# A change to a kernel

A Trainium2 kernel in Tile. Each change is traced through the code before it is run; then its result is given, and at the end why.

## The inputs

From the reference program:

~~~python
D_MODEL = 1024
BATCH = 1
SEQ = 128
DEPTH = 1
DEC_BATCH = 1
DEC_SEQ = 2048
PAST_LEN = 128
GRID_W = 64
W_BR = 512
N_BRANCH = 3
H_A = 4
DK = 128
DV = 128
CONV_K = 3
DELTA_CHUNK = 64
G_B = 4
CH_B = W_BR // G_B
CHUNK_B = 128
G_C = 4
CH_C = W_BR // G_C
N_IN = 3 * W_BR + 4 * H_A + 6 * W_BR + N_BRANCH * D_MODEL
EPS = 1e-6
kernel_name = 'hybrid_delta_sgu_fourier_flow_step'
_drawn_inputs = setup_inputs
def setup_inputs(seed: int = 0) -> dict:
    key = jax.random.key(seed)
    ks = jax.random.split(key, 24)
    nrm = lambda k, s: jax.random.normal(k, s, jnp.float32)
    dt = jnp.exp(jax.random.uniform(ks[8], (DEPTH, 2, H_A), jnp.float32) * (np.log(0.1) - np.log(0.001)) + np.log(0.001))
    return {
        'x_prompt': nrm(ks[0], (BATCH, SEQ, D_MODEL)),
        'x_sample': nrm(ks[1], (DEC_BATCH, DEC_SEQ, D_MODEL)),
        'state_delta': 0.5 * nrm(ks[2], (DEC_BATCH, DEPTH, 2, H_A, DK, DV)),
        'c': nrm(ks[3], (DEC_BATCH, D_MODEL)),
        'c_ctx': nrm(ks[4], (D_MODEL,)),
        'ln_g': 1.0 + 0.05 * nrm(ks[5], (DEPTH, D_MODEL)),
        'w_ada': 0.5 * D_MODEL ** -0.5 * nrm(ks[6], (DEPTH, D_MODEL, 3 * D_MODEL)),
        'b_ada': 0.02 * nrm(ks[7], (DEPTH, 3 * D_MODEL)),
        'w_in': D_MODEL ** -0.5 * nrm(ks[9], (DEPTH, D_MODEL, N_IN)),
        'conv_w': CONV_K ** -0.5 * nrm(ks[10], (DEPTH, CONV_K, 3 * W_BR)),
        'a_log': jnp.log(jax.random.uniform(ks[11], (DEPTH, 2, H_A), jnp.float32, 1.0, 16.0)),
        'dt_bias': dt + jnp.log(-jnp.expm1(-dt)),
        'o_norm_g': 1.0 + 0.05 * nrm(ks[12], (DEPTH, DV)),
        'sgu_norm_g': 1.0 + 0.05 * nrm(ks[13], (DEPTH, W_BR)),
        'w_spatial': CHUNK_B ** -0.5 * nrm(ks[14], (DEPTH, G_B, CHUNK_B, CHUNK_B)),
        'b_spatial': 1.0 + 0.02 * nrm(ks[15], (DEPTH, G_B, CHUNK_B)),
        'w_branch': W_BR ** -0.5 * nrm(ks[16], (DEPTH, N_BRANCH, W_BR, D_MODEL)),
        'w_out': D_MODEL ** -0.5 * nrm(ks[17], (DEPTH, D_MODEL, D_MODEL)),
        'final_g': 1.0 + 0.05 * nrm(ks[18], (D_MODEL,)),
    }
def setup_inputs(seed=0):
    import zlib
    import numpy as np
    out = dict(_drawn_inputs(seed))
    spreads = {}
    factors = {'state_delta': 4.312, 'o_norm_g': 8.0, 'sgu_norm_g': 8.0, 'b_spatial': 8.0}
    for name, (base, spread) in spreads.items():
        noise = np.random.default_rng([zlib.crc32(name.encode()), seed]).standard_normal(out[name].shape)
        drawn = base * np.exp(spread * noise) if base else spread * noise
        out[name] = __import__('jax').numpy.asarray(drawn.astype(out[name].dtype))
    for name, factor in factors.items():
        out[name] = (out[name] * factor).astype(out[name].dtype)
    return out
~~~

## The kernel

This version passes the check below. Parts that the changes do not touch are left out, as marked.

~~~python
import math
from contextlib import ExitStack
import numpy as np
import concourse.bass as bass
import concourse.tile as tile
from concourse import mybir
from concourse._compat import with_exitstack
F32 = mybir.dt.float32
F16 = mybir.dt.float16
I32 = mybir.dt.int32
BF16 = mybir.dt.bfloat16
AF = mybir.ActivationFunctionType
# ... lines 13 to 15 left out
AX = mybir.AxisListType
P = 128
D = 1024
KT = 8
NS = 2048
NP = 128
NTOK = NS + NP
NCH = NTOK // P
H = 4
WB = 512
# ... lines 26 to 29 left out
XB = 4
AD = (0, 2, 4, 6)
CQ = 545
FS = 4096.0
# ... lines 34 to 47 left out
def _const_array():
# ... lines 49 to 64 left out
    out["bm"] = (b32[:, None] == np.arange(4)[None, :]) * 1.0
# ... lines 66 to 71 left out
    d2 = np.zeros((P, 64, 2))
    for r in range(2):
        d2[r * 64:(r + 1) * 64, :, r] = f
    out["dft2"] = d2.reshape(P, P)
    ang = 2 * np.pi * (i[:, None] * i[None, :] % P) / P
    C128, S128 = np.cos(ang) / math.sqrt(P), np.sin(ang) / math.sqrt(P)
# ... lines 78 to 82 left out
    C32, S32 = np.cos(ang) / math.sqrt(32), np.sin(ang) / math.sqrt(32)
# ... lines 84 to 93 left out
    return np.ascontiguousarray(np.concatenate([out[n_] for n_, _ in _CONSTS], 1).astype(np.float32))
# ... lines 95 to 97 left out
def hybrid_flow_kernel(ctx: ExitStack, tc: tile.TileContext, x_prompt, x_sample, state_delta, c, c_ctx, ln_g, w_ada,
                       b_ada, w_in, conv_w, a_log, dt_bias, o_norm_g, sgu_norm_g, w_spatial, b_spatial, w_branch,
                       w_out, final_g, consts, y_prompt, y_sample, new_state, dbg=None):
    nc = tc.nc
    V, A, G, PE, SY = nc.vector, nc.scalar, nc.gpsimd, nc.tensor, nc.sync
    uid, rot = [0], [0]
    def nm(s):
        uid[0] += 1
        return f"{s}_{uid[0]}"
    def pool(stack, name, bufs, **kw):
        return stack.enter_context(tc.tile_pool(name=name, bufs=bufs, **kw))
    def sb(pl, shape, tag, dt=F32, bufs=None):
        kw = {} if bufs is None else {"bufs": bufs}
        return pl.tile(list(shape), dt, tag=tag, name=nm(tag), **kw)
    cp = pool(ctx, "cp", 1)
    xnp = pool(ctx, "xnp", 1)
    wp = pool(ctx, "wp", 2)
    drp = pool(ctx, "drp", 1, space=DRAM)
    ps_mm = pool(ctx, "ps_mm", 3, space=PSUM)
# ... lines 117 to 119 left out
    ep = pool(ctx, "ep", 2)
# ... lines 121 to 125 left out
    def dram(name, shape, dt=F32):
        return drp.tile(list(shape), dt, tag=name, name=name)
    cs_ = ExitStack()
    csp = pool(cs_, "csp", 1, side="right")
    cst = sb(csp, [P, _CF], "cst")
    SY.dma_start(cst, consts[:, 0:_CF])
    K = {n_: cst[:, a:b] for n_, (a, b) in _COFF.items() if b <= _CF}
    ident, ones = K["ident"], K["ones"]
    ones16 = sb(cp, [P, P], "ones16", BF16)
    G.memset(ones16, 1.0)
    mhalf = sb(cp, [P, 1], "mhalf")
# ... lines 137 to 142 stand in the diff
    def scales(ss, pl, tag):
        ps = bank(ps_x, [P, 1])
        sb16 = sb(pl, [P, 1], tag + "b", BF16)
        V.tensor_copy(sb16, ss)
        mm(ps, ones16, sb16)
        t = sb(pl, [P, 4], tag)
        V.tensor_copy(t[:, 0:1], ps)
        h = t[:, 3:4].bitcast(I32)
        V.tensor_scalar(h, t[:, 0:1].bitcast(I32), 24, None, ALU.logical_shift_right)
        V.tensor_scalar(t[:, 1:2].bitcast(I32), h, -8388608.0, 204.0 * 8388608, ALU.mult, ALU.add)
        V.tensor_scalar(t[:, 2:3].bitcast(I32), h, 8388608.0, 50.0 * 8388608, ALU.mult, ALU.add)
        return t[:, 1:2], t[:, 2:3]
    def load_w(src, nkt, cols=P, hi=None, lo=None, tag="w", bufs=5):
        return convert(read_w(src, nkt, cols, tag), nkt, cols, hi, lo, tag, bufs)
    def read_w(src, nkt, cols=P, tag="w"):
        st = sb(wp, [P, nkt, cols], "wst" if cols == P else tag + "st", bufs=2 if cols == P else 1)
        SY.dma_start(st, src.rearrange("(k p) c -> p k c", p=P))
        return st
    def converting(w, st, nkt, cols=P, hi=None, lo=None, tag="w", bufs=5):
        wpool = bwp[0] if tag == "b" else wp
        if tag == "v":
            hi, lo = [t[:, vfilled[0]] for t in v4]
            vfilled[0] += 1
        w.hi = sb(wpool, [P, nkt, cols], tag + "hi", F16, bufs=bufs) if hi is None else hi
        w.lo = sb(wpool, [P, nkt, cols], tag + "lo", F16, bufs=bufs) if lo is None else lo
        ss = sb(wp, [P, 1], "wss", bufs=4)
        A.activation(w.lo, st, AF.Square, accum_out=ss)
        yield
        s, inv = scales(ss, wp, "wsc")
# ... lines 172 to 174 left out
        A.activation(w.hi, st, AF.Copy, scale=s)
        V.scalar_tensor_tensor(w.lo, st, s, w.hi, ALU.mult, ALU.subtract)
    def convert(st, nkt, *args, **kw):
        w = _W()
        for _ in converting(w, st, nkt, *args, **kw):
            pass
        return w
    xh = sb(xnp, [P, KT, NTOK], "xh", F16)
    xl = sb(xnp, [P, KT, NTOK], "xl", F16)
    def gemm_T(ps, w, c0, rh, rl, nkt=KT, start=True, stop=True):
        for k in range(nkt):
            mm(ps, w.hi[:, k, c0:c0 + P], rh[:, k, :], start and k == 0, False)
            mm(ps, w.hi[:, k, c0:c0 + P], rl[:, k, :], False, False)
            mm(ps, w.lo[:, k, c0:c0 + P], rh[:, k, :], False, stop and k == nkt - 1)
    def gemm_N(ps, lh, ll, w, c0, n, nkt=KT):
        for k in range(nkt):
            mm(ps, lh[:, k, :], w.hi[:, k, c0:c0 + n], k == 0, False)
            mm(ps, lh[:, k, :], w.lo[:, k, c0:c0 + n], False, False)
            mm(ps, ll[:, k, :], w.hi[:, k, c0:c0 + n], False, k == nkt - 1)
# ... lines 194 to 205 left out
    v4, vfilled = [], [0]
    wdone, wnext, wread, wlate, bwp, wsteps = [], [0], [], [0], [], []
    def read_next():
        if len(wread) < min(len(wdone) + 2, len(wlist)):
            src, nkt, tag, bufs = wlist[len(wread)]
            wread.append(read_w(src, nkt))
# ... lines 212 to 220 left out
    def fetch(upto):
        while len(wdone) < min(upto, len(wlist)):
            src, nkt, tag, bufs = wlist[len(wdone)]
# ... lines 224 to 242 left out
    class Pace:
# ... lines 244 to 247 left out
        def tick(self, us):
            weight_step()
            self.acc += us
# ... lines 251 to 260 left out
    p0p = pool(p0, "p0p", 2)
    prc = sb(p0p, [16, P], "prc", bufs=1)
    SY.dma_start(prc[0:8, :], c.rearrange("o (k p) -> (o k) p", p=P))
    SY.dma_start(prc[8:16, :], c_ctx.rearrange("(k p) -> k p", p=P))
    pp = bank(ps_x, [P, 2, KT])
    PE.transpose(pp.rearrange("p g k -> p (g k)"), prc, ident[:16, :16])
    sc = sb(cp, [P, 2, KT], "sc")
    A.activation(sc, pp, AF.Sigmoid)
# ... lines 269 to 275 stand in the diff
        SY.dma_start(prm[8:44, :], conv_w[0].rearrange("t (k p) -> (t k) p", p=P))
        SY.dma_start(prm[44:48, :], sgu_norm_g.rearrange("o (k p) -> (o k) p", p=P))
        SY.dma_start(prm[48:49, :], o_norm_g)
        SY.dma_start(prm[49:65, :], b_ada[0, 0:2 * D].rearrange("(k p) -> k p", p=P))
        pp = bank(ps_x, [P, NPRM])
        PE.transpose(pp, prm, ident[:NPRM, :NPRM])
        V.tensor_copy(pc, pp)
    convw = lambda j, ct: pc[:, 8 + j * 12 + ct:8 + j * 12 + ct + 1]
# ... lines 284 to 286 left out
    G.memset(sel, 0.0)
    for g in range(2):
        G.memset(sel[:, g, g:g + 1], 1.0)
    def ada_sum(acc, st, ks, fresh=True):
        for g in range(2):
            for i, k in enumerate(ks):
                if i == 0 and fresh:
                    V.tensor_scalar(acc[:, g, :], st[:, i, :], scT[:, k, g:g + 1], None, ALU.mult)
                else:
                    V.scalar_tensor_tensor(acc[:, g, :], st[:, i, :], scT[:, k, g:g + 1], acc[:, g, :], ALU.mult, ALU.add)
    pa = bank(ps_x, [P, 16, 2])
    xts = {}
    def load_x(t0, tn):
        xt = sb(p0p, [P, tn // P, D], "xt")
        SY.dma_start(xt, xrows(t0, tn).rearrange("(j p) d -> p j d", p=P))
        xts[t0] = xt
    for blk in range(8):
# ... lines 304 to 306 left out
        ps = bank(ps_d, [2, 256])
        for k0 in range(0, KT, 4):
            st = sb(p0p, [P, 4, 256], "ast", bufs=8)
            last_ada = SY.dma_start(st, w_ada_[k0 * P:(k0 + 4) * P, blk * 256:(blk + 1) * 256].rearrange("(k p) c -> p k c", p=P))
            if k0 and blk in AD:
                acc = sb(p0p, [P, 2, 256], "aacc")
                ada_sum(acc, st, range(k0, k0 + 4))
                for g in range(2):
                    mm(ps, sel[:, g, :], acc[:, g, :], False, g == 1)
                continue
            for k in range(4):
                mm(ps, scT[:, k0 + k, :], st[:, k, :], k0 + k == 0, k0 + k == KT - 1)
        adr = sb(p0p, [2, 256], "adr")
# ... lines 320 to 324 left out
    with tc.high_priority():
        spread = lambda a, b: pc[:, a:b].rearrange("p (k o) -> p k o", o=1).to_broadcast([P, KT, 2])
        V.tensor_tensor(sh, pa[:, 0:8, :], spread(49, 57), ALU.add)
        V.tensor_tensor(ms, pa[:, 8:16, :], spread(57, 65), ALU.add)
        V.scalar_tensor_tensor(ms, ms, 1.0, spread(0, 8), ALU.add, ALU.mult)
        bnd = sb(cp, [P, 2, 2 * KT], "bnd")
        bss = sb(cp, [P, 3], "bss")
        A.activation(bnd[:, 0, :], ms.rearrange("p k g -> p (k g)"), AF.Square, scale=math.sqrt(2.0 * D), accum_out=bss[:, 0:1])
        A.activation(bnd[:, 1, :], sh.rearrange("p k g -> p (k g)"), AF.Square, scale=math.sqrt(2.0), accum_out=bss[:, 1:2])
        V.tensor_add(bss[:, 2:3], bss[:, 0:1], bss[:, 1:2])
        sx, isx = scales(bss[:, 2:3], cp, "xsc")
        V.tensor_scalar(ms, ms, sx, None, ALU.mult)
        V.tensor_scalar(sh, sh, sx, None, ALU.mult)
    szD = dram("sz", [H, P, NTOK])
    with tc.issue_after(last_ada.ins):
# ... lines 340 to 343 left out
        bdp = sb(wp, [P, KT, 32], "bdp", F16, bufs=1)
        bdw = load_w(w_in_[:, C_BD:C_BD + 16], KT, 16, hi=bdp[:, :, 0:16], lo=bdp[:, :, 16:32], tag="d")
    szlate = []
    for ti, (t0, tn) in enumerate(TBS):
# ... lines 348 to 352 left out
        jk = sb(p0p, [P, D], "jk", F16, bufs=1)
        xss = sb(p0p, [P, nt], "xss")
        for j in range(nt):
            A.activation(jk, xt[:, j, :], AF.Square, accum_out=xss[:, j:j + 1])
        rs = sb(p0p, [P, nt], "rs")
# ... lines 358 to 360 left out
        for k in range(KT):
# ... lines 362 to 364 left out
            t = sb(p0p, [P, tn], "xm", bufs=3)
            V.tensor_scalar(t, ps, ms[:, k, g:g + 1], sh[:, k, g:g + 1], ALU.mult, ALU.add)
            A.copy(xh[:, k, t0:t0 + tn], t)
            G.tensor_tensor(xl[:, k, t0:t0 + tn], t, xh[:, k, t0:t0 + tn], ALU.subtract)
        for g in range(4):
            ps = bank(ps_d if tn == P and g % 2 else ps_mm, [P, tn])
            gemm_T(ps, zaw[g], 0, xh[:, :, t0:t0 + tn], xl[:, :, t0:t0 + tn])
            sg = sb(ep, [P, tn], "sg", bufs=4)
            A.activation(sg, ps, AF.Sigmoid, scale=zaw[g].inv)
            V.scalar_tensor_tensor(sg, ps, zaw[g].inv, sg, ALU.mult, ALU.mult)
            if szlate:
                SY.dma_start(*szlate.pop())
            szlate.append((szD[g, :, t0:t0 + tn], sg))
# ... lines 378 to 389 stand in the diff
    dq = pool(dl, "dqa", 1, side="right")
    cfs = ExitStack()
    cf = sb(pool(cfs, "cfp", 1), [P, _CW - _CF], "cf")
    v4s = ExitStack()
    v4p = pool(v4s, "v4p", 1)
    v4.extend(sb(v4p, [P, 4, KT, P], n_, F16) for n_ in ("v4hi", "v4lo"))
    a1 = ExitStack()
    a1p = pool(a1, "a1p", 2)
    def decays():
        pbs = sb(dq, [P, NCH, 16], "sq")
        for c0, c1 in ((0, 9), (9, NCH)):
            pb = bank(ps_mm, [P, c1 - c0, 32])
            for t in range(c0, c1):
                ts = slice(t * P, (t + 1) * P)
                for k in range(KT):
                    if k == KT - 1:
                        mm(pb[:, t - c0, 0:16], xl[:, k, ts], bdp[:, k, 0:16], False, False)
                    mm(pb[:, t - c0, :], xh[:, k, ts], bdp[:, k, :], k == 0, k == KT - 1)
                    if k < KT - 1:
                        mm(pb[:, t - c0, 0:16], xl[:, k, ts], bdp[:, k, 0:16], False, False)
            A.copy(pbs[:, c0:c1, :], pb[:, :, 16:32])
            V.tensor_tensor(pbs[:, c0:c1, :], pbs[:, c0:c1, :], pb[:, :, 0:16], ALU.add)
# ... lines 412 to 417 stand in the diff
        dec, e0, e1, e2 = [blob[:, i * 160:i * 160 + NH] for i in range(4)]
        dec = dec.rearrange("p (d c h) -> p d c h", d=2, h=H)
        for d in range(2):
            V.tensor_scalar(dec[:, d], pbv[:, 1, d], bdw.inv, None, ALU.mult)
        dtb = sb(a1p, [P, 2, H], "dtb", bufs=1)
        al = sb(a1p, [P, 2, H], "al", bufs=1)
# ... lines 424 to 426 left out
        for d in range(2):
            V.tensor_tensor(dec[:, d], dec[:, d], dtb[:, d, :].rearrange("p (o h) -> p o h", o=1).to_broadcast([P, NCH, H]), ALU.add)
        flat = lambda t: t.rearrange("p d c h -> p (d c h)")
        V.scalar_tensor_tensor(e0, flat(dec), -1.0, flat(dec), ALU.mult, ALU.max)
        A.activation(e0, e0, AF.Exp, scale=-1.0)
        V.tensor_scalar(e1, e0, 1.0, None, ALU.add)
        A.activation(e2, e1, AF.Ln)
        V.tensor_scalar(e1, e1, -1.0, 1e-30, ALU.add, ALU.max)
        V.reciprocal(e1, e1)
        V.tensor_mul(e2, e2, e1)
        V.tensor_scalar(e1, e0, -0.5, 1.0, ALU.mult, ALU.add)
        V.tensor_tensor(e2, e2, e1, ALU.max)
        V.tensor_mul(e2, e2, e0)
        V.scalar_tensor_tensor(e2, flat(dec), 0.0, e2, ALU.max, ALU.add)
        yield 1
        gg = e1.rearrange("p (d c h) -> p d c h", d=2, h=H)
        for d in range(2):
            V.scalar_tensor_tensor(gg[:, d], e2.rearrange("p (d c h) -> p d c h", d=2, h=H)[:, d], -1.0,
                                   al[:, d, :].rearrange("p (o h) -> p o h", o=1).to_broadcast([P, NCH, H]), ALU.mult, ALU.mult)
        pg = bank(ps_d, [P, 2, NH])
        HN = NH // 2
        for d, tri in ((0, "tri_f"), (1, "tri_b")):
            mm(pg[:, 0, d * HN:(d + 1) * HN], K[tri], flat(gg)[:, d * HN:(d + 1) * HN])
        mm(pg[:, 1, :], ones, flat(gg))
        gam = e0.rearrange("p (d c h) -> p d c h", d=2, h=H)
        V.tensor_copy(flat(gam), pg[:, 0, :])
        A.activation(flat(eg), flat(gam), AF.Exp)
# ... lines 454 to 460 stand in the diff
            pt = bank(ps_d, [HN, P])
            PE.transpose(pt, flat(gam)[:, d * HN:(d + 1) * HN], ident)
            gr = sb(a1p, [HN, P], "gr", bufs=1)
            V.tensor_copy(gr, pt)
            SY.dma_start(gamR[d], gr)
        negs = cst[:, _COFF["neg_f"][0]:_COFF["neg_b"][1]].rearrange("p (d o i) -> p d o i", d=2, o=1).to_broadcast([P, 2, H, P])
        def rows_of(t):
            if t % 5 in (0, 1):
                row = sb(dq, [P, 2, WB], "dc", bufs=2)
            elif t % 5 == 2:
                row = sb(dq, [P, 1024], "E").rearrange("p (d x) -> p d x", d=2)
            else:
                if t % 5 == 3:
                    xb[0] = sb(dq, [P, 2048], "XB")
# ... lines 475 to 486 left out
        for t in range(NCH):
            if t + 3 < NCH:
# ... lines 489 to 491 left out
            V.tensor_tensor(row, row, g4, ALU.subtract)
# ... lines 493 to 502 left out
    for ct in range(12):
        w = getw(1, 2)
        for half in range(1):
            raw = sb(a1p, [P, LP], "raw")
            G.memset(raw[:, 0:1], 0.0)
            G.memset(raw[:, NS + 1:NS + 3], 0.0)
            G.memset(raw[:, LP - 1:LP], 0.0)
            for t0, tn in TBS:
# ... lines 511 to 514 left out
                with tc.high_priority():
                    A.activation(raw[:, o:o + tn], ps, AF.Copy, scale=w.inv)
                pace.tick(tn / 100)
            y = sb(a1p, [P, LP - 2], "cy")
            V.tensor_scalar(y, raw[:, 0:LP - 2], convw(0, ct), None, ALU.mult)
            V.scalar_tensor_tensor(y, raw[:, 1:LP - 1], convw(1, ct), y, ALU.mult, ALU.add)
            V.scalar_tensor_tensor(y, raw[:, 2:LP], convw(2, ct), y, ALU.mult, ALU.add)
            for c0 in range(0, LP - 2, CQ):
                c1 = min(c0 + CQ, LP - 2)
# ... lines 524 to 537 stand in the diff
    GROUPS = [[16], list(range(0, 4)), list(range(4, 8)), list(range(8, 12)), list(range(12, 16))]
    ndD = [dram(f"nd{g}", [2, P, len(ts), H, 32]) for g, ts in enumerate(GROUPS)]
    eD = [dram(f"ei{g}", [2, P, len(ts), H, 64]) for g, ts in enumerate(GROUPS)]
    hs = lambda h: slice(h * P, (h + 1) * P)
    def chunk_off(t):
# ... lines 543 to 553 stand in the diff
    def late(dst, src):
        if owed:
            SY.dma_start(*owed.pop())
        if dst is not None:
            owed.append((dst, src))
    def prep(g, ci, t, nxt, held):
        tok = sb(dq, [P, 2, WB], "tok")
        ss = sb(dq, [P, 2, H], "ss2", bufs=2)
        cur = dict(held)
        def turned(part):
            ps = bank(ps_d, [P, WB])
            for h in range(H):
                PE.transpose(ps[:, hs(h)], cur[part][:, h, :], ident)
# ... lines 567 to 603 stand in the diff
            for h in range(H):
                V.scalar_tensor_tensor(n_[:, hs(h)], ps[:, hs(h)], beta[:, d, t, h:h + 1], dc[:, d, hs(h)], ALU.mult, ALU.mult)
            for B in range(4):
                G.tensor_copy(nd[32 * B:32 * B + 32, d], h3(n_)[32 * B:32 * B + 32, :, 32 * B:32 * B + 32])
            n16 = sb(d2, [P, 2, WB], "n16", F16, bufs=3)
            A.activation(n16[:, 0, :], n_, AF.Copy, scale=FS)
            V.scalar_tensor_tensor(n16[:, 1, :], n_, FS, n16[:, 0, :], ALU.mult, ALU.subtract)
            late(nD[d][t], n16)
            yield 1
# ... lines 613 to 623 stand in the diff
        SY.dma_start(dc, decD[t])
        return dc
    def base_inverse(g):
        nt = len(GROUPS[g])
        nb = 4 * nt
        XB = sb(dq, [P, 2048], "XB")
        X, tmp = XB[:, 0:1024], XB[:, 1024:2048]
        E = sb(dq, [P, 1024], "E")
        if nt < 4:
            V.memset(X, 0.0)
            V.memset(tmp, 0.0)
        b3 = lambda t_: t_.rearrange("p (j i) -> p j i", j=32)
        blk = lambda t_, d, B: b3(t_[d * 64 + B * 16:d * 64 + B * 16 + nb, :])
        for d in range(2):
            for B in range(4):
                SY.dma_start(blk(X if d == 0 else tmp, d, B), ndD[g][d, 32 * B:32 * B + 32].rearrange("j t h i -> (t h) j i"))
        for _ in range(8):
            yield 0
        V.tensor_copy(b3(X[64:P, :]), tmp[64:P, :].rearrange("p (i j) -> p j i", j=32))
        G.memset(E, 0.0)
        G.memset(E[:, 0:1024:33], 1.0)
        X3, E3 = b3(X), b3(E)
        for k in range(31, 0, -1):
# ... lines 647 to 649 left out
            V.tensor_tensor(E3[:, 0:k, k:32], E3[:, 0:k, k:32], t3, ALU.subtract)
# ... lines 651 to 653 left out
        V.tensor_copy(both[:, :, 1, :], E.rearrange("p (i j) -> p j i", j=32))
        A.copy(both[:, :, 0, :], b3(E))
# ... lines 656 to 661 left out
                if B % 2:
                    yield 1
    def level(d, t):
        g = 0 if t == 16 else 1 + t // 4
        ci = t - GROUPS[g][0]
        n_ = sb(dq, [P, 2, WB], "sn", F16, bufs=2)
# ... lines 668 to 693 stand in the diff
        for h in range(H):
# ... lines 695 to 701 stand in the diff
        yield R
        ps12 = bank(ps_lev, [P, 2, H, 2, 32])
        ps1, ps2 = ps12[0:64, 0], ps12[:, 1]
        for h in range(H):
            mm3(ps1[:, h], (Q[:, 0, h, :], Q[:, 1, h, :]), sub(R16, h, 1 - b0))
        for h in range(H):
            mm3(ps2[:, h].rearrange("p a c -> p (a c)"), [R16[:, l, h].rearrange("p a b c -> p (a b c)") for l in range(2)], (Q[:, 0, h, :], Q[:, 1, h, :]))
# ... lines 709 to 724 stand in the diff
        A.activation(T16[ra, 0, :, a, b0, :], src, AF.Copy, scale=-1.0 / FS)
        V.scalar_tensor_tensor(T16[ra, 1, :, a, b0, :], src, -1.0 / FS, T16[ra, 0, :, a, b0, :], ALU.mult, ALU.subtract)
        half = lambda t_, h, a_: (t_[:, 0, h, a_].rearrange("p b c -> p (b c)"), t_[:, 1, h, a_].rearrange("p b c -> p (b c)"))
        ps = bank(ps_lev, [P, H, 64])
# ... lines 729 to 735 stand in the diff
        yield R
# ... lines 737 to 755 stand in the diff
        else:
            V.tensor_tensor(h3(o), h3(ps), bc(rq[:, t, :], P), ALU.mult)
        yield 1
        if d == 0:
            SY.dma_start(ofD[t], o)
        else:
            finish(t, o)
            yield 1
    def scan_dir(d):
        order = [16] + (list(range(16)) if d == 0 else list(range(15, -1, -1)))
        lev = level(d, order[0])
        R = next(lev)
        for _ in range(5):
            yield 1
# ... lines 770 to 834 stand in the diff
        SY.dma_start(of, ofD[t])
        G.tensor_tensor(o, o, of, ALU.add)
        A.activation(of, o, AF.Square)
        ss = sb(dq, [P, H], "oss")
        V.tensor_reduce(ss, h3(of), AX.X, ALU.add)
        rsqrt(ss, ss, 1.0 / P, H)
        V.tensor_tensor(h3(o), h3(o), bc(ss, P), ALU.mult)
        ps = bank(ps_out, [P, WB])
        for h in range(H):
            PE.transpose(ps[:, hs(h)], o[:, hs(h)], ident)
        SY.dma_start(h3(of), szD[:, :, t * P:(t + 1) * P].rearrange("h p t -> p h t"))
        V.scalar_tensor_tensor(o, ps, ong, of, ALU.mult, ALU.mult)
        A.activation(of, o, AF.Square, accum_out=oss[0][:, t:t + 1])
        SY.dma_start(obD[0][:, :, t * P:(t + 1) * P].rearrange("h p t -> p h t"), h3(o))
    def delta():
        nonlocal dq
        seq = [(g, ci, t) for g, ts in enumerate(GROUPS) for ci, t in enumerate(ts)]
        held = {1: rows(1, 16), 2: rows(2, 16), 0: rows(0, 16), "dc": decay_rows(16)}
        for _ in range(4):
            yield 1
        base = iter(())
        for i_, (g, ci, t) in enumerate(seq):
# ... lines 857 to 861 left out
            for n_, _ in enumerate(prep(g, ci, t, seq[i_ + 1][2] if i_ < 16 else None, held)):
# ... lines 863 to 865 left out
        late(None, None)
        for r_ in base:
            if r_:
                yield 1
        for _ in base_inverse(4):
# ... lines 871 to 876 stand in the diff
            yield from scan_dir(d)
        dl.close()
        dps.close()
    pace.start(delta(), QUOTA)
    def silu_unit(ti, w):
        t0, tn = TBS[ti]
        ps = bank(ps_mm, [P, tn])
        gemm_T(ps, w, 0, xh[:, :, t0:t0 + tn], xl[:, :, t0:t0 + tn])
        sg = sb(ep, [P, tn], "sg", bufs=4)
        with tc.high_priority():
            A.activation(sg, ps, AF.Sigmoid, scale=w.inv)
# ... lines 888 to 890 left out
    def gate_unit(n, g, ti, w, src, sg=None):
# ... lines 892 to 895 left out
        o = sb(ep, [P, tn], "st", bufs=3)
        G.tensor_tensor(o, sg, src, ALU.mult)
        A.activation(sg, o, AF.Square, accum_out=oss[n][:, g * 5 + ti:g * 5 + ti + 1])
        G.dma_start(obD[n][g, :, t0:t0 + tn], o)
        pace.tick(tn / 100 if own else 0.2)
    vsD = dram("vs", [4, P, NTOK])
# ... lines 902 to 907 left out
    ps = bank(ps_x, [P, 4, P])
# ... lines 909 to 911 left out
    vinv = sb(ep, [P, 4], "vinv", bufs=1)
    for i in range(4):
        V.tensor_copy(vinv[:, i:i + 1], vw[i].inv)
    def spatial(t, vn):
        vs = sb(bp, [P, 4, P], "vs", bufs=4)
        ps = bank(ps_x, [P, 4, P])
        for g in range(4):
            mm(ps[:, g, :], vn[:, g, :], wsT[:, g, :])
        for g in range(4):
            V.scalar_tensor_tensor(vs[:, g, :], ps[:, g, :], sgug(g), bsp[:, g, :], ALU.mult, ALU.add)
# ... lines 922 to 926 left out
    for t in range(NCH):
        ps = bank(ps_mm, [P, 4, P])
        ts = slice(t * P, (t + 1) * P)
        for k in range(KT):
            mm(ps, xh[:, k, ts], v4[0][:, :, k, :], k == 0, False)
            mm(ps, xh[:, k, ts], v4[1][:, :, k, :], False, False)
            mm(ps, xl[:, k, ts], v4[0][:, :, k, :], False, k == KT - 1)
        vn = sb(ep, [P, WB], "sg", bufs=4).rearrange("p (i c) -> p i c", i=4)
        with tc.high_priority():
            V.tensor_tensor(vn, ps, vinv.rearrange("p (i o) -> p i o", o=1).to_broadcast([P, 4, P]), ALU.mult)
        sq = sb(ep, [P, WB], "st", bufs=3)
        ss = sb(bp, [P, 1], "vss", bufs=3)
        A.activation(sq, vn.rearrange("p i c -> p (i c)"), AF.Square, accum_out=ss)
        rsqrt(ss, ss, 1.0 / WB, 1)
# ... lines 941 to 944 left out
        V.tensor_scalar(vn, vn, ss, None, ALU.mult)
# ... lines 946 to 956 left out
    vnext = sb(vp, [P, NTOK], "vrow")
    SY.dma_start(vnext, vsD[0])
    for g in range(4):
# ... lines 960 to 964 left out
        for ti, (t0, tn) in enumerate(TBS):
            st = vrow[:, t0:t0 + tn]
# ... lines 967 to 981 left out
    for g in range(4):
        xw, zw = getw(2, 2)
        for gh in range(1):
# ... lines 985 to 1025 left out
            def rows_out(q4, X2):
# ... lines 1027 to 1031 left out
                us = sb(fp, [P, 8, 32], "us", bufs=2)
# ... lines 1033 to 1042 left out
            fronts, held = [], None
            for q4 in range(5):
# ... lines 1045 to 1051 left out
                held = nx
                if q4 == 2:
                    ps = bank(ps_x, [P, P])
                    mm(ps, K["dftcs"][:, 0:P], yp[:, 0:P], True, False)
                    mm(ps, K["dftms"], yp[:, P:2 * P], False, True)
                    A.copy(yT[:, NS:NTOK], ps)
# ... lines 1058 to 1061 left out
    mD = dram("mrg", [KT, P, NTOK])
# ... lines 1063 to 1065 left out
    big = pool(ms_, "big", 1)
    o16 = sb(big, [P, 2, 4, NTOK], "big", F16)
    def branch_scale(n, cols):
        ss = sb(ep, [P, 1], "bss2")
        V.tensor_reduce(ss, oss[n][:, 0:cols], AX.X, ALU.add)
        return scales(ss, ep, "bsc")
    def branch_block(n, s, t0, tn):
        for g in range(4):
            st = sb(ep, [P, tn], "st", bufs=3)
            SY.dma_start(st, obD[n][g, :, t0:t0 + tn])
            yield
            A.activation(o16[:, 0, g, t0:t0 + tn], st, AF.Copy, scale=s)
            V.scalar_tensor_tensor(o16[:, 1, g, t0:t0 + tn], st, s, o16[:, 0, g, t0:t0 + tn], ALU.mult, ALU.subtract)
    def merge(n, first, inv, each=None, halves=HALVES, mid=None, then=None):
        steps, sinv = iter(()), None
        for db in range(KT):
            gw, bw = getw(2, 2)
            binv = sb(ep, [P, 2], "binv")
# ... lines 1084 to 1087 left out
            if db == KT - 1 and then is not None:
                s_, sinv = branch_scale(*then)
            for h0, hn, tbs in halves:
                mrow = sb(big, [P, hn], "mrow", bufs=2)
# ... lines 1092 to 1095 left out
                for t0, tn in tbs:
                    if first and db == 0:
                        for tb in TBS[0:2] if t0 == 0 else TBS[TBS.index((t0, tn)) + 1:][:1]:
                            for _ in branch_block(n, s1_, *tb):
# ... lines 1100 to 1102 left out
                    sg = sb(ep, [P, tn], "sg", bufs=4)
                    with tc.high_priority():
                        A.activation(sg, ps, AF.Sigmoid, scale=gw.inv)
# ... lines 1106 to 1111 left out
                    else:
                        with tc.high_priority():
                            V.scalar_tensor_tensor(sg, ps, binv[:, 1:2], sg, ALU.mult, ALU.mult)
                        G.tensor_tensor(mr, mr, sg, ALU.add)
                    pace.tick(tn * MT)
                    if sinv is not None:
                        for _ in steps:
                            pass
                        steps = branch_block(then[0], s_, t0, tn)
                        next(steps, 0)
                (SY if first else G).dma_start(mD[db][:, h0:h0 + hn], mrow)
                if mid is not None and db == KT - 1:
                    mid(h0)
        for _ in steps:
            pass
        return sinv
    gateD = dram("gate", [2, D])
    def gate_rows():
        for blk in range(4):
            cs = slice(2 * D + blk * 256, 2 * D + (blk + 1) * 256)
            acc = sb(ep, [P, 512], "sg", bufs=4).rearrange("p (g c) -> p g c", g=2)
            for k0 in range(0, KT, 4):
                st = sb(wp, [P, 4, 256], "wst", bufs=2)
                SY.dma_start(st, w_ada_[k0 * P:(k0 + 4) * P, cs].rearrange("(k p) c -> p k c", p=P))
# ... lines 1136 to 1142 stand in the diff
                mm(ps, sel[:, g, :], acc[:, g, :], g == 0, g == 1)
            V.tensor_add(gr, ps, gr)
            SY.dma_start(gateD[:, blk * 256:(blk + 1) * 256], gr)
    gates = gate_rows()
    s1_, inv_ = branch_scale(1, 20)
    inv_ = merge(1, True, inv_, then=(2, 20))
# ... lines 1149 to 1154 left out
    whi = sb(orp, [P, KT, D], "wohi", F16)
    wlo = sb(orp, [P, KT, D], "wolo", F16)
# ... lines 1157 to 1160 left out
    def out_prep(t, pl, tag, hl=None):
        mt = sb(pl, [P, KT, P], tag, bufs=2)
        SY.dma_start(mt, mD[:, :, t * P:(t + 1) * P].rearrange("k p t -> p k t"))
        if hl is None:
            mh = sb(orp, [P, KT, P], "mh", F16, bufs=3)
            ml = sb(orp, [P, KT, P], "ml", F16, bufs=3)
        else:
            mh = sb(wp, [P, KT, P], "whi", F16, bufs=5)
            ml = sb(wp, [P, KT, P], "wlo", F16, bufs=5)
        ss = sb(orp, [P, 1], "mss", bufs=2)
        with tc.high_priority():
            A.activation(ml, mt, AF.Square, accum_out=ss)
            s, inv = scales(ss, orp, "msc")
            A.activation(mh, mt, AF.Copy, scale=s)
            V.scalar_tensor_tensor(ml, mt, s, mh, ALU.mult, ALU.subtract)
# ... lines 1176 to 1179 left out
    def half_gate(i):
        t = sb(ep, [P, 512], "st", bufs=3)
        SY.dma_start(t, gateD[1:2, i * 512:(i + 1) * 512].to_broadcast([P, 512]))
        gp.append(t)
    def ahead_out(h0):
        if h0:
            for i, t in enumerate(order[:5]):
                pre.append(out_prep(t, *((wp, "wst") if i % 3 else (big, "mrow")), None if i < 3 else wp))
# ... lines 1188 to 1190 left out
    def scale_gate(out, src, inv):
        k = inv.shape[-1]
        G.tensor_tensor(out.rearrange("p (k x) -> p k x", k=k), src.rearrange("p (k x) -> p k x", k=k),
                        inv.rearrange("p (k o) -> p k o", o=1).to_broadcast([P, k, P]), ALU.mult)
    order = [16] + list(range(8, 16)) + list(range(8))
    def tail(db):
        out_w(db)
        if db == KT - 1:
            for _ in gates:
# ... lines 1200 to 1209 left out
    part = sb(op, [P, 2], "part", bufs=1)
# ... lines 1211 to 1261 left out
~~~

## The check

Each version is built for the chip and then run in the instruction-level simulator with its race detector on. The run must end, and the outputs must be finite and agree with the reference within bounds. A version can fail by a data race, a semaphore race, a deadlock, NaN or inf, wrong values, a read of memory that it has not written, or a refusal by the build. The simulator fills memory that was never written with NaN and refuses most reads of bytes that still belong to an earlier tile. Tile gives a tile its slot at its first write; tiles of one tag take their slots in the order in which the code first writes them, while other ready work may be reordered; a deadlock over slots is found when the kernel is built.

## Change 1, to the kernel above

~~~diff
--- before.py
+++ after.py
@@ -137,6 +137,10 @@
     G.memset(mhalf, -0.5)
     def mm(out, l, r, start=True, stop=True):
         PE.matmul(out, l, r, start=start, stop=stop)
+    def mm3(out, l, r):
+        mm(out, l[0], r[0], True, False)
+        mm(out, l[0], r[1], False, False)
+        mm(out, l[1], r[0], False, True)
     def rsqrt(out, ss, mul, w):
         G.tensor_scalar(out, ss, mul, EPS, ALU.mult, ALU.add)
         G.tensor_tensor(out, out, mhalf.to_broadcast([P, w]), ALU.pow)
@@ -269,7 +273,7 @@
     scT = sb(cp, [P, KT, 2], "scT")
     V.tensor_mul(scT.rearrange("p k g -> p g k"), sc, pp)
     NPRM = 65
-    prm = sb(csp, [NPRM, P], "prm")
+    prm = sb(p0p, [NPRM, P], "prm", bufs=1)
     pc = sb(cp, [P, NPRM], "pc")
     def columns():
         SY.dma_start(prm[0:8, :], ln_g.rearrange("o (k p) -> (o k) p", p=P))
@@ -378,12 +382,15 @@
     SY.dma_start(*szlate.pop())
     p0.close()
     ahead(2)
+    def h3(ap):
+        return ap.rearrange("p (h x) -> p h x", h=H)
     LP = NTOK + 4
     dps = ExitStack()
     dp = pool(dps, "dp", 1, side="right")
     dsh = [P, 2, NCH, H]
     beta, eg, egl, ed, neg = [sb(dp, dsh, n_) for n_ in ("beta", "eg", "egl", "ed", "neg")]
     rq = sb(dp, [P, NCH, H], "rq")
+    vqs = sb(dp, [P, 12], "vqs")
     decD = [dram(f"dec{t}", [P, 2, WB]) for t in range(NCH)]
     qkvD = dram("qkv", [12, P, LP - 2])
     dl = ExitStack()
@@ -412,6 +419,7 @@
         pbv = pbs.rearrange("p c (s d h) -> p s d c h", s=2, d=2)
         for d in range(2):
             A.activation(beta[:, d], pbv[:, 0, d], AF.Sigmoid, scale=bdw.inv)
+        V.tensor_scalar(beta, beta, 1.0 / (FS * FS), None, ALU.mult)
         yield 1
         NH = 2 * NCH * H
         blob = sb(dq, [P, 2, WB], "tok").rearrange("p d x -> p (d x)")
@@ -454,7 +462,8 @@
         A.activation(flat(egl), pg[:, 1, :], AF.Exp)
         V.tensor_tensor(flat(ed), pg[:, 1, :], flat(gam), ALU.subtract)
         A.activation(flat(ed), flat(ed), AF.Exp)
-        V.tensor_scalar(flat(neg), flat(eg), -1.0, None, ALU.mult)
+        V.tensor_scalar(flat(ed), flat(ed), FS, None, ALU.mult)
+        V.tensor_scalar(flat(neg), flat(eg), -1.0 / FS, None, ALU.mult)
         yield 1
         gamR = dram("gamR", [2, NCH * H, P])
         for d in range(2):
@@ -524,14 +533,29 @@
                 A.activation(raw[:, 1 + c0:1 + c1], y[:, c0:c1], AF.Sigmoid)
                 G.tensor_tensor(y[:, c0:c1], y[:, c0:c1], raw[:, 1 + c0:1 + c1], ALU.mult)
             G.dma_start(qkvD[ct], y)
+            if ct < 4 or ct > 7:
+                A.activation(raw[:, 1:LP - 1], y, AF.Square, accum_out=vqs[:, ct:ct + 1])
     wsn = sb(ep, [P, WB], "st", bufs=3).rearrange("p (g q) -> p g q", g=4)
     SY.dma_start(wsn, w_spatial[0].rearrange("g p q -> p g q"))
     pace.drain()
+    s0 = sb(dq, [P, 2, WB], "tok")
+    for d in range(2):
+        SY.dma_start(h3(s0[:, d]), state_delta[0, 0, d].rearrange("h k v -> k h v"))
+    A.activation(sb(dq, [P, 1024], "E"), s0.rearrange("p d x -> p (d x)"), AF.Square, scale=math.sqrt(8.0), accum_out=vqs[:, 4:5])
+    bnds = sb(dp, [P, 4], "bnds")
+    V.tensor_reduce(bnds[:, 0:1], vqs[:, 0:4], AX.X, ALU.add)
+    V.tensor_reduce(bnds[:, 1:2], vqs[:, 8:12], AX.X, ALU.add)
+    V.scalar_tensor_tensor(bnds[:, 1:2], bnds[:, 1:2], 8.0 * NTOK, vqs[:, 4:5], ALU.mult, ALU.add)
+    qs, iqs = scales(bnds[:, 0:1], dp, "qsc")
+    us, ius = scales(bnds[:, 1:2], dp, "usc")
+    V.tensor_mul(bnds[:, 2:3], iqs, ius)
+    V.tensor_scalar(bnds[:, 3:4], ius, 1.0 / FS, None, ALU.mult)
     a1.close()
-    kTD = [dram(f"kT{t}", [P, WB]) for t in range(NCH)]
+    kTD = [dram(f"kT{t}", [P, 2, WB], F16) for t in range(NCH)]
+    qTD = [dram(f"qT{t}", [P, 2, WB], F16) for t in range(NCH)]
     kvD = [dram(f"kv{t}", [P, 2, WB]) for t in range(NCH)]
     nD = [[dram(f"n{d}_{t}", [P, 2, WB], F16) for t in range(NCH)] for d in range(2)]
-    qkD = [[dram(f"qk{d}_{t}", [P, WB]) for t in range(NCH)] for d in range(2)]
+    qkD = [[dram(f"qk{d}_{t}", [P, 2, WB], F16) for t in range(NCH)] for d in range(2)]
     ofD = [dram(f"of{t}", [P, WB]) for t in range(NCH)]
     obD = [dram(f"br{n}", [4, P, NTOK]) for n in range(3)]
     oss = [sb(cp, [P, 20], f"oss{n}") for n in range(3)]
@@ -543,11 +567,9 @@
         return t * P if t < 16 else NS + 2
     def bc(col, n):
         return col.rearrange("p (h o) -> p h o", o=1).to_broadcast([P, H, n])
-    def h3(ap):
-        return ap.rearrange("p (h x) -> p h x", h=H)
     d2 = pool(dl, "dqc", 1, side="right")
     def rows(part, t):
-        x = sb(d2, [P, H, P], "kq" if part else "qr", bufs=3 if part else 2)
+        x = sb(d2, [P, H, P], "kq" if part else "qr", bufs=3 if part else 1)
         SY.dma_start(x, qkvD[part * 4:part * 4 + 4, :, chunk_off(t):chunk_off(t) + P].rearrange("h p t -> p h t"))
         return x
     owed = []
@@ -567,37 +589,44 @@
             return ps
         def norm(ps, i):
             sq = sb(dq, [P, WB], "sq")
-            A.activation(sq, ps, AF.Square)
-            V.tensor_reduce(ss[:, i, :], h3(sq), AX.X, ALU.add)
+            for h in range(H):
+                A.activation(sq[:, hs(h)], ps[:, hs(h)], AF.Square, accum_out=ss[:, i, h:h + 1])
             G.tensor_scalar(ss[:, i, :], ss[:, i, :], EPS, None, ALU.add)
             G.tensor_tensor(ss[:, i, :], ss[:, i, :], mhalf.to_broadcast([P, H]), ALU.pow)
         def more(key, make):
             if nxt is not None:
                 held[key] = make()
         more(1, lambda: rows(1, nxt))
-        more(0, lambda: rows(0, nxt))
         ps = turned(1)
         norm(ps, 1)
         V.tensor_tensor(h3(tok[:, 0, :]), h3(ps), bc(ss[:, 1, :], P), ALU.mult)
         yield 1
-        A.copy(tok[:, 1, :], turned(2))
+        A.activation(tok[:, 1, :], turned(2), AF.Copy, scale=us)
         more("dc", lambda: decay_rows(nxt))
         norm(turned(0), 0)
         G.tensor_scalar(rq[:, t, :], ss[:, 0, :], P ** -0.5, None, ALU.mult)
+        Q16 = sb(d2, [P, 2, WB], "q16", F16)
+        qr = cur[0].rearrange("p h x -> p (h x)")
+        A.activation(Q16[:, 0, :], qr, AF.Copy, scale=qs)
+        V.scalar_tensor_tensor(Q16[:, 1, :], qr, qs, Q16[:, 0, :], ALU.mult, ALU.subtract)
         yield 1
         G.dma_start(kvD[t], tok)
-        T = sb(d2, [P, WB], "T")
+        T = sb(d2, [P, 2, WB], "T", F16)
         ps = bank(ps_d, [P, WB])
         for h in range(H):
             PE.transpose(ps[:, hs(h)], tok[:, 0, hs(h)], ident)
-        A.copy(T, ps)
-        A.dma_start(kTD[t], T)
+        A.activation(T[:, 0, :], ps, AF.Copy, scale=FS)
+        V.scalar_tensor_tensor(T[:, 1, :], ps, FS, T[:, 0, :], ALU.mult, ALU.subtract)
         more(2, lambda: rows(2, nxt))
+        late(qTD[t], Q16)
         yield 1
-        dc, qr = cur["dc"], cur[0]
+        more(0, lambda: rows(0, nxt))
+        late(kTD[t], T)
+        dc = cur["dc"]
         ps = bank(ps_d, [P, WB])
+        pair = lambda t_, h: (t_[:, 0, hs(h)], t_[:, 1, hs(h)])
         for h in range(H):
-            mm(ps[:, hs(h)], T[:, hs(h)], T[:, hs(h)])
+            mm3(ps[:, hs(h)], pair(T, h), pair(T, h))
         nd = sb(d2, [P, 2, H, 32], "nd", bufs=2)
         for d in range(2):
             n_ = sb(d2, [P, WB], "n32", bufs=3)
@@ -613,11 +642,14 @@
         G.dma_start(ndD[g][:, :, ci].rearrange("d p h i -> p d h i"), nd)
         ps = bank(ps_d, [P, WB])
         for h in range(H):
-            mm(ps[:, hs(h)], T[:, hs(h)], qr[:, h, :])
+            mm3(ps[:, hs(h)], pair(T, h), pair(Q16, h))
         for d in range(2):
             q_ = sb(d2, [P, WB], "n32", bufs=3)
             V.tensor_mul(q_, ps, dc[:, d, :])
-            late(qkD[d][t], q_)
+            p16 = sb(d2, [P, 2, WB], "n16", F16, bufs=3)
+            A.activation(p16[:, 0, :], q_, AF.Copy, scale=1.0 / FS)
+            V.scalar_tensor_tensor(p16[:, 1, :], q_, 1.0 / FS, p16[:, 0, :], ALU.mult, ALU.subtract)
+            late(qkD[d][t], p16)
             yield 1
     def decay_rows(t):
         dc = sb(dq, [P, 2, WB], "dc", bufs=2)
@@ -668,26 +700,20 @@
         SY.dma_start(n_, nD[d][t])
         e32 = sb(dq, [P, H, 2, 32], "e32")
         SY.dma_start(e32.rearrange("p h w c -> p h (w c)"), eD[g][d, :, ci])
-        e3 = e32[:, :, d, :]
-        R = sb(dq, [P, WB], "R", bufs=2)
+        R16 = sb(dq, [P, 2, H, 2, 2, 32], "R16", F16, bufs=2)
+        R = R16.rearrange("p l h a b c -> p l (h a b c)")
         yield R
         ec = sb(dq, [P, H, 2, 2, 32], "ec", F16)
         A.activation(ec[:, :, :, 0, :], e32, AF.Copy, scale=FS)
         V.scalar_tensor_tensor(ec[:, :, :, 1, :], e32, FS, ec[:, :, :, 0, :], ALU.mult, ALU.subtract)
-        R16 = sb(dq, [P, 2, H, 2, 2, 32], "R16", F16, bufs=2)
         T16 = sb(dq, [P, 2, H, 2, 2, 32], "T16", F16)
         bm = K["bm"].rearrange("p (o b x) -> p o b x", o=1, x=1).to_broadcast([P, H, 4, 32])
         wide = lambda t_: t_.rearrange("p h (o c) -> p h o c", o=1).to_broadcast([P, H, 4, 32])
-        G.tensor_tensor(R.rearrange("p (h b c) -> p h b c", h=H, b=4), wide(e3), bm, ALU.mult)
         for which, dst in ((0, R16), (1, T16)):
             for l in range(2):
                 G.tensor_tensor(dst[:, l].rearrange("p h a b c -> p h (a b) c"), wide(ec[:, :, which ^ d, l, :]), bm, ALU.mult)
         yield R
         b0 = d
-        def mm3(out, l, r):
-            mm(out, l[0], r[0], True, False)
-            mm(out, l[0], r[1], False, False)
-            mm(out, l[1], r[0], False, True)
         nl = lambda h: (n_[:, 0, hs(h)], n_[:, 1, hs(h)])
         sub = lambda t_, h, b: (t_[:, 0, h, :, b, :], t_[:, 1, h, :, b, :])
         ps = bank(ps_lev, [P, H, 64])
@@ -695,7 +721,7 @@
             mm3(ps[:, h].rearrange("p (a c) -> p a c", a=2), nl(h), sub(T16, h, b0))
         Q = sb(dq, [P, 2, H, 64], "Q", F16, bufs=2)
         m1 = K["m1f" if d == 0 else "m1b"].rearrange("p (o a x) -> p o a x", o=1, x=1).to_broadcast([P, H, 2, 32])
-        f = sb(dq, [P, H, 64], "q32", bufs=2)
+        f = sb(dq, [P, H, 64], "q32")
         V.tensor_tensor(f.rearrange("p h (a c) -> p h a c", a=2), ps.rearrange("p h (a c) -> p h a c", a=2), m1, ALU.mult)
         A.activation(Q[:, 0], f, AF.Copy, scale=1.0 / FS)
         V.scalar_tensor_tensor(Q[:, 1], f, 1.0 / FS, Q[:, 0], ALU.mult, ALU.subtract)
@@ -709,16 +735,11 @@
         yield R
         a0 = d
         rows = lambda a, b: slice(64 * a + 32 * b, 64 * a + 32 * b + 32)
-        v4 = R.rearrange("p (h a b c) -> p h a b c", h=H, a=2, b=2)
-        i2 = 1.0 / (FS * FS)
-        for a in range(2):
+        for a in (1 - a0, a0):
             ra = rows(a, b0)
-            V.tensor_scalar(v4[ra, :, a, 1 - b0, :], ps1[32 * a:32 * a + 32, :, a, :], -i2, None, ALU.mult)
-        a = 1 - a0
-        ra = rows(a, b0)
-        src = ps1[32 * a:32 * a + 32, :, a, :]
-        A.activation(R16[ra, 0, :, a, 1 - b0, :], src, AF.Copy, scale=-1.0 / FS)
-        V.scalar_tensor_tensor(R16[ra, 1, :, a, 1 - b0, :], src, -1.0 / FS, R16[ra, 0, :, a, 1 - b0, :], ALU.mult, ALU.subtract)
+            src = ps1[32 * a:32 * a + 32, :, a, :]
+            A.activation(R16[ra, 0, :, a, 1 - b0, :], src, AF.Copy, scale=-1.0 / FS)
+            V.scalar_tensor_tensor(R16[ra, 1, :, a, 1 - b0, :], src, -1.0 / FS, R16[ra, 0, :, a, 1 - b0, :], ALU.mult, ALU.subtract)
         a = a0
         ra = rows(a, 1 - b0)
         src = ps2[ra, :, a, :]
@@ -729,7 +750,7 @@
         for h in range(H):
             mm3(ps[:, h], nl(h), half(T16, h, a0))
         Q = sb(dq, [P, 2, H, 64], "Q", F16, bufs=2)
-        f = sb(dq, [P, H, 64], "q32", bufs=2)
+        f = sb(dq, [P, H, 64], "q32")
         V.tensor_scalar(f, ps, K["m2f" if d == 0 else "m2b"], None, ALU.mult)
         A.activation(Q[:, 0], f, AF.Copy, scale=1.0 / FS)
         V.scalar_tensor_tensor(Q[:, 1], f, 1.0 / FS, Q[:, 0], ALU.mult, ALU.subtract)
@@ -737,19 +758,25 @@
         ps = bank(ps_lev, [64, H, 64])
         for h in range(H):
             mm3(ps[:, h], (Q[:, 0, h, :], Q[:, 1, h, :]), half(R16, h, 1 - a0))
-        V.tensor_scalar(v4[64 * a0:64 * a0 + 64, :, 1 - a0].rearrange("p h b c -> p h (b c)"), ps, -i2, None, ALU.mult)
+        top = [R16[64 * a0:64 * a0 + 64, l, :, 1 - a0].rearrange("p h b c -> p h (b c)") for l in range(2)]
+        A.activation(top[0], ps, AF.Copy, scale=-1.0 / FS)
+        V.scalar_tensor_tensor(top[1], ps, -1.0 / FS, top[0], ALU.mult, ALU.subtract)
         yield R
+    pair = lambda t_, h: (t_[:, 0, hs(h)], t_[:, 1, hs(h)])
+    def split(t_, src, scale=1.0):
+        A.activation(t_[:, 0, :], src, AF.Copy, scale=scale)
+        V.scalar_tensor_tensor(t_[:, 1, :], src, scale, t_[:, 0, :], ALU.mult, ALU.subtract)
     def attend(d, t, S, u, qk_, qT_):
         o = sb(dq, [P, WB], "o")
         if S is not None:
             ps = bank(ps_out, [P, WB])
             for h in range(H):
-                mm(ps[:, hs(h)], qT_[:, hs(h)], S[:, hs(h)])
+                mm3(ps[:, hs(h)], pair(qT_, h), pair(S, h))
             for h in range(H):
                 A.activation(o[:, hs(h)], ps[:, hs(h)], AF.Copy, scale=eg[:, d, t, h:h + 1])
         ps = bank(ps_out, [P, WB])
         for h in range(H):
-            mm(ps[:, hs(h)], qk_[:, hs(h)], u[:, hs(h)])
+            mm3(ps[:, hs(h)], pair(qk_, h), pair(u, h))
         if S is not None:
             for h in range(H):
                 V.scalar_tensor_tensor(o[:, hs(h)], ps[:, hs(h)], rq[:, t, h:h + 1], o[:, hs(h)], ALU.mult, ALU.add)
@@ -770,65 +797,73 @@
         for R in lev:
             yield 1
             yield 1
-        S = held = None
+        S = S16 = held = None
         for s_, t in enumerate(order):
             nlev = level(d, order[s_ + 1]) if s_ < 16 else iter(())
             R2 = next(nlev, None)
-            kT_ = sb(dq, [P, WB], "sk")
+            kT_ = sb(dq, [P, 2, WB], "sk", F16)
             kn_ = sb(dq, [P, WB], "skn")
             v_ = sb(dq, [P, WB], "sv")
             if S is not None:
                 SY.dma_start(kT_, kTD[t])
             SY.dma_start(v_, kvD[t][:, 1, :])
             SY.dma_start(kn_, kvD[t][:, 0, :])
-            for h in range(H):
-                G.tensor_scalar(kn_[:, hs(h)], kn_[:, hs(h)], ed[:, d, t, h:h + 1], None, ALU.mult)
+            G.tensor_tensor(h3(kn_), h3(kn_), bc(ed[:, d, t, :], P), ALU.mult)
+            kn16 = sb(dq, [P, 2, WB], "kn16", F16)
+            A.copy(kn16[:, 0, :], kn_)
+            G.tensor_tensor(kn16[:, 1, :], kn_, kn16[:, 0, :], ALU.subtract)
             if S is not None:
                 ps = bank(ps_chain, [P, WB])
                 for h in range(H):
-                    mm(ps[:, hs(h)], kT_[:, hs(h)], S[:, hs(h)])
+                    mm3(ps[:, hs(h)], pair(kT_, h), pair(S16, h))
                 for h in range(H):
                     V.scalar_tensor_tensor(v_[:, hs(h)], ps[:, hs(h)], neg[:, d, t, h:h + 1], v_[:, hs(h)], ALU.mult, ALU.add)
+            v16 = sb(dq, [P, 2, WB], "v16", F16)
+            split(v16, v_)
             yield 1
             next(nlev, None)
             if held is not None:
                 yield from attend(d, *held)
-            qk_ = sb(dq, [P, WB], "sqk")
+            qk_ = sb(dq, [P, 2, WB], "sqk", F16)
             qT_ = None
             if S is not None:
-                qT_ = sb(dq, [P, WB], "sq_")
-                SY.dma_start(h3(qT_), qkvD[0:4, :, chunk_off(t):chunk_off(t) + P].rearrange("h p t -> p h t"))
+                qT_ = sb(dq, [P, 2, WB], "sq_", F16)
+                SY.dma_start(qT_, qTD[t])
             SY.dma_start(qk_, qkD[d][t])
             ps = bank(ps_chain, [P, WB])
             for h in range(H):
-                mm(ps[:, hs(h)], R[:, hs(h)], v_[:, hs(h)])
-            u = sb(dq, [P, WB], "u")
-            V.tensor_tensor(h3(u), h3(ps), bc(beta[:, d, t, :], P), ALU.mult)
+                mm3(ps[:, hs(h)], pair(R, h), pair(v16, h))
+            V.tensor_tensor(h3(v_), h3(ps), bc(beta[:, d, t, :], P), ALU.mult)
+            u = sb(dq, [P, 2, WB], "u", F16)
+            split(u, v_)
             next(nlev, None)
             yield 1
             last = s_ == 16
-            S2 = None
+            S2 = S216 = None
             if not last:
                 ps = bank(ps_chain, [P, WB])
                 for h in range(H):
-                    mm(ps[:, hs(h)], kn_[:, hs(h)], u[:, hs(h)])
-                S2 = sb(dq, [P, WB], "S", bufs=2)
+                    mm3(ps[:, hs(h)], pair(kn16, h), pair(u, h))
                 if S is not None:
+                    S2 = S
                     for h in range(H):
                         V.scalar_tensor_tensor(S2[:, hs(h)], S[:, hs(h)], egl[:, d, t, h:h + 1], ps[:, hs(h)], ALU.mult, ALU.add)
                 else:
-                    A.copy(S2, ps)
-                    SY.dma_start(new_state[0, 0, d].rearrange("h k v -> k h v"), h3(S2))
+                    st = sb(dq, [P, WB], "o")
+                    A.activation(st, ps, AF.Copy, scale=bnds[:, 3:4])
+                    SY.dma_start(new_state[0, 0, d].rearrange("h k v -> k h v"), h3(st))
+                    S2 = sb(dq, [P, WB], "S")
+                    SY.dma_start(h3(S2), state_delta[0, 0, d].rearrange("h k v -> k h v"))
+                    V.tensor_scalar(S2, S2, us, FS, ALU.mult, ALU.mult)
+                S216 = sb(dq, [P, 2, WB], "S16", F16, bufs=2)
+                split(S216, S2, 1.0 / FS)
                 next(nlev, None)
                 yield 1
-            if s_ == 0:
-                S2 = sb(dq, [P, WB], "S", bufs=2)
-                SY.dma_start(h3(S2), state_delta[0, 0, d].rearrange("h k v -> k h v"))
             for _ in nlev:
                 pass
             yield 1
-            held = (t, S, u, qk_, qT_)
-            S, R = S2, R2
+            held = (t, S16, u, qk_, qT_)
+            S, S16, R = S2, S216, R2
         yield from attend(d, *held)
     def finish(t, o):
         of = sb(dq, [P, WB], "of")
@@ -871,6 +906,8 @@
             yield 1
         dl.close()
         dq = pool(dl, "dqb", 1, side="right")
+        V.tensor_scalar(rq, rq, bnds[:, 2:3], None, ALU.mult)
+        V.tensor_scalar(beta, beta, FS, None, ALU.mult)
         for d in range(2):
             V.tensor_tensor(eg[:, d], eg[:, d], rq, ALU.mult)
         for d in range(2):
@@ -1136,7 +1173,7 @@
                 yield 1
                 ada_sum(acc, st, range(k0, k0 + 4), k0 == 0)
                 yield 1
-            gr = sb(big, [2, 256], "gr", bufs=1)
+            gr = sb(ep, [P, 512], "st", bufs=3)[0:2, 0:256]
             SY.dma_start(gr, b_ada_[None, cs].to_broadcast([2, 256]))
             ps = bank(ps_x, [2, 256])
             for g in range(2):
~~~

### Trace

1. Hunks in order.
 - `mm3` is hoisted beside `mm`.
 - `prm` moves from `csp` to `p0p`.
 - `h3` is hoisted; `vqs` is new in `dp`.
 - `beta` is divided by FS², `ed` multiplied by FS, `neg` divided by FS.
 - The conv loop gains square sums. `s0` takes tag "tok", a scratch takes "E", and `bnds`, `qs`, `us` appear. `kTD`, `qTD`, `qkD` become F16 pairs.
 - "qr" goes to 1 buffer. `prep` makes `Q16`, a pair `T`, and `p16` on tag "n16".
 - `level` drops fp32 `R` and yields `R16`; "q32" goes to 1 buffer.
 - `attend` and `scan_dir` use `mm3` with `kn16`, `v16`, `u`, `S16`; `S` has one slot.
 - `delta` rescales `rq` and `beta`; `gr` moves to `ep` "st".

2. `prm` in `p0p`: the tile follows `p0p = pool(p0, "p0p", 2)`. The DMAs cover rows 0–7, 8–43, 44–47, 48, 49–64, so all 65 rows are written before `PE.transpose(pp, prm, ...)`. `pc` is consumed before `p0.close()`. The call of `columns()` is left out. 512 B leave `csp` and enter `p0p`. Nothing is unwritten.

3. Square sums: does `y` hold unwritten columns? `raw` has LP = 2180 columns: 0 is zeroed, 1..2048 are sample, 2049–2050 zeroed, 2051..2178 prompt, 2179 zeroed. `y` has 2178 columns, silu'd in chunks of 545, the last ending at 2178. All are written and finite. `raw[:, 1:LP - 1]` is overwritten only after `G` reads it as sigmoid, a tracked WAR. For ct = 0..3 and 8..11 one column of `vqs` each is written, and column 4 comes from the state. The reduces read 0:4, 8:12 and 4:5 only, so columns 5–7 are never read.

4. `s0` on "tok" and the scratch on "E": their earlier users are in `decays`, and `pace.drain()` stands before. `dq` is still the "dqa" pool, since `delta` starts later. Both d halves of `s0` are loaded before the Square. `h3` is now defined by then. This closes.

5. Scale size: `scales` gives s = 2^(77−h) with h = E>>1, so s·sqrt(ss) lies near 2^13.5 to 2^14.5, under fp16's 65504. For q, ss is the sum of all q², so |q|·qs is bounded. For v and state the bound is 8·NTOK·Σv² + 8·Σs²; with Σv² near 3e5 the root is near 7e4 and `us` near 0.2. An fp16 lo part then has an absolute step near 6e-8 against values near 0.2. Precision stays ample.

6. Algebra in `prep`: `T` = FS·k, with normalised k at most 4096 in size. `ps` = FS²·kk, times beta/FS² gives n as before. `ps` for qk is FS·qs·kq; `p16` = that/FS = qs·kq·decay. `tok[:, 1]` = us·v. The lo parts subtract the hi parts just written. All operands start at partition 0, so the Trainium skill's two-SBUF-input quadrant hang does not apply.

7. "qr" with one buffer: `rows(0, 16)` fills it; `more(0, ...)` is now called after `turned(0)` and both `Q16` instructions read `cur[0]`. The final product uses `Q16`, not `qr`. Thus the reload waits only on earlier work. No slot cycle.

8. `late` with `T`, `Q16` and "n16": each `late` issues the previous pair. Calls per trip are qTD, kTD, n0, n1, p0, p1. `Q16`'s store is issued at the kTD call and `T`'s at n0. p1 stays owed until the next trip's qTD call, before another "n16" is written. Four tiles rotate over 3 slots with at most one unsaved store. The last chunk is flushed by `late(None, None)`. No read of a missing store.

9. `mm3` groups in a bank: head 0's three matmuls end before head 1's start. By the PSUM page of the Trainium skill, `first_mm` clears bits of the bank but not data, so a finished head keeps its sum. No groups interleave within these loops.

10. `level`: old `R` used `e32[:, :, d, :]`; `R16` uses `which ^ d` with which = 0, the same. Scale is FS. `ps1` = FS², written with −1/FS, so FS again. The loop `for a in (1 - a0, a0)` now writes also the a0 block. Is it read wrongly later? `ps2` reads `R16` earlier in program order, and `half(R16, h, 1 - a0)` takes only the other columns. `top` covers [64, H, 64], matching `ps`, with the result again at FS. For d = 1 `ps` starts at partition 0 and `top` at 64; one input is PSUM and one SBUF, so not the two-SBUF-input case. Every old fp32 block has a successor, the a0 diagonal included.

11. `R` yields: `R[:, l, hs(h)]` is 128 columns (2·2·32) of head h. `R16` has two slots; step s writes that of s+1, while step s reads its own, and the one of s−1 was last read in step s−1. The yield count of `level` is unchanged.

12. Scan algebra. S = FS·us·state, and `S16` = S/FS. `kT_`·`S16` = FS·us·kS; times `neg` = −eg/FS gives us·(v − eg·kS). `R`·`v16` = FS·us·x. `beta` after `delta`'s extra FS is beta/FS, giving `u` in units of us. `kn16`·`u` = FS·us, matching S. New state is multiplied by ius/FS. Outputs carry qs·us and `rq` carries iqs·ius, also folded into `eg`; `neg` was taken from `eg` before that. Both directions share one rescale, placed before the loop. Values agree.

13. Slots in the scan. `S16` of step s+1 takes the slot of s−1, whose last reader is `attend(d, *held)` earlier in step s. `u`, "sqk" and "sq_" are rewritten after that same `attend`. `S` is updated in place; the matmuls read `S16`, so nothing wants the old fp32 value. For d = 1 the `S` load waits for d = 0's last split, already traced. "o" for `st` is taken at s_ = 0, with `held` None. At s_ = 0 `kT_` and `qT_` are neither written nor read, and `held` carries `S16` = None. No unwritten read.

14. `gr` on "st": only the [0:2, 0:256] part is written, added and stored, with no yield between. A waiting `branch_block` tile keeps one of three slots, so others remain. `half_gate` calls are in left-out lines, but they read `gateD`, which needs these rows first.

15. Names: `us` in `rows_out` and `tick` is local, `rows` in `level` is local, and `pair` in `prep` is local. Printed lines rebind none of these closures. Space: "dqb" loses `R` 4096, one `S` 2048, one "q32" 1024 and gains `S16` 4096, `kn16` 2048, `v16` 2048: +1024 B, far below "dqa" with "dqc" that it replaces. "dqc" trades one "qr" for `q16`; `big` loses `gr`. `dp` grows by a few small tiles, against 512 B less in `csp`.

16. Weighing: no printed line yields a fault. The riskiest access is the a0 and `top` writes into `R16`, now the scan's operand; step 10 closes it through `half(R16, h, 1 - a0)` and the −1/FS scales. The in-place `S` closes by `S16`. The remaining risk is space in left-out pools. The forecast is a pass.

Verdict before the run: it passes the check (chance of passing: 88 in 100).

### Result

The version passed the check.

## Why change 1 passed

A near version deadlocked:

~~~text
DeadlockException: Deadlock detected!
Tile wst_3078_23219 (needed by I-23220, InstDMACopy from kernel.py::163) is waiting for a slot of tag 'wst' of pool 'wp' (bufs=2); all of that tag's slots are held by wst_3021_22867, wst_3076_23214.
Tile mrow_3145_23677 (needed by I-23678, InstDMACopy from kernel.py::1130) is waiting for a slot of tag 'mrow' of pool 'big' (bufs=2); all of that tag's slots are held by mrow_3104_23392, mrow_3127_23529.
Tile b_3110_23471 (needed by I-23472, InstMatmult from kernel.py::139) is waiting for a slot of tag 'b' of pool 'ps_mm' (bufs=3); all of that tag's slots are held by b_3105_23402, b_3107_23429, b_3108_23444.
[cut]
~~~

From that version to this one:

~~~diff
--- before.py
+++ after.py
@@ -1174,5 +1174,5 @@
                 ada_sum(acc, st, range(k0, k0 + 4), k0 == 0)
                 yield 1
-            gr = st[0:2, 0, :]
+            gr = sb(ep, [P, 512], "st", bufs=3)[0:2, 0:256]
             SY.dma_start(gr, b_ada_[None, cs].to_broadcast([2, 256]))
             ps = bank(ps_x, [2, 256])
~~~

The place that could most easily have broken is `gr` in `gate_rows`. The generator runs in pieces between other code, and its `st` is one of two "wst" slots that `read_w` also needs through `SY.dma_start(st, ...)`.

In the passing version `ada_sum` is the last reader of `st`, and it comes before the closing `yield 1`. After that yield `gr = sb(ep, [P, 512], "st", bufs=3)[0:2, 0:256]` takes a tile of another tag. It is filled, added and stored with no further yield.

With `gr = st[0:2, 0, :]` the same "wst" tile was still to be written and stored after the yield. Its slot therefore stayed held while the resumed code asked for more "wst" tiles. The message fits: `wst_3078_23219` waits for a slot held by `wst_3021_22867` and `wst_3076_23214`. The much older `wst_3021_22867` is likely the paused `st`. If so, its late uses come after `wst_3078_23219`'s load in code order. The waits on `mrow_3145_23677` and `b_3110_23471` then likely follow. The list is cut, and why `wst_3076_23214` stayed held is not shown.

The deciding rule comes from the message and the code: a slot is free only after its tile's last access, so an access after a yield can hold it across the yield, where that access cannot be reordered ahead of the code in between.

On a chip. No chip run of this version is shown, and a pass in the simulator leaves that open.

The trace in hindsight. The forecast was right. Step 14 looked at the right place: `gr` is a tile of another tag, "written, added and stored, with no yield between", so no yield stands between its accesses. It did not say that `st` itself is finished before the closing yield, which is what the near version undid. Step 16 ranked the `R16` writes as riskiest instead. One sentence of step 2 is false: `pc` is not consumed before `p0.close()`, since `convw` reads it in the conv loop after that line. This does no harm, because `pc` is a tile of `cp`; the tile that moved is `prm`, and its printed reader is the transpose in `columns()`. Recounted, step 15's "dqb" change is 8192 − 7168 = +1024 B per partition, as stated. Step 14 rested partly on left-out `half_gate` calls, and step 15's space on left-out pools; the pass settles both doubts for the build.

To carry over. When a generator's scratch is moved into a tile it already holds, check whether that adds an access after a yield, and whether the code run meanwhile needs the same tag's slots.
